# A change to a kernel

A Trainium2 kernel in raw Bass. Each change is traced through the code before it is run; then its result is given, and at the end why.

## The inputs

From the reference program:

~~~python
D_MODEL = 1024
BATCH = 1
SEQ = 256
DEPTH = 2
N_A_LAYERS = DEPTH // 2
N_B_LAYERS = DEPTH - N_A_LAYERS
M_HEADS = 4
M_DV = D_MODEL // M_HEADS
M_DK = M_DV // 2
M_CHUNK = 64
GATE_CAP = 15.0
M_QK_W = M_HEADS * M_DK
M_V_W = M_HEADS * M_DV
M_IN_COLS = 2 * M_QK_W + 2 * M_V_W + 2 * M_HEADS
M_SPLITS = [M_QK_W, 2 * M_QK_W, 2 * M_QK_W + M_V_W, 2 * M_QK_W + 2 * M_V_W, 2 * M_QK_W + 2 * M_V_W + M_HEADS]
A_HEAD_DIM = 64
A_Q_HEADS = D_MODEL // A_HEAD_DIM
A_KV_HEADS = 4
A_GROUP = A_Q_HEADS // A_KV_HEADS
WINDOW = 128
ROPE_DIM = A_HEAD_DIM // 4
ROPE_THETA = 500000.0
D_FF = 4 * D_MODEL
PLE_DIM = 256
LN_EPS = 1e-5
DEEPNORM_ALPHA = (2 * DEPTH) ** 0.25
DEEPNORM_BETA = (8 * DEPTH) ** -0.25
DEPTH_2 = 1
HEAD_DIM = 64
N_HEADS_NSA = 8
N_KV_NSA = 2
GROUP_NSA = N_HEADS_NSA // N_KV_NSA
N_HEADS_FOX = 8
MIX_WIDTH = (N_HEADS_NSA + N_HEADS_FOX) * HEAD_DIM
NSA_Q_W = N_HEADS_NSA * HEAD_DIM
NSA_KV_W = N_KV_NSA * HEAD_DIM
FOX_W = N_HEADS_FOX * HEAD_DIM
D_PLE = 256
def setup_inputs(seed=0):
    out = dict(first_inputs(seed))
    for name, value in second_inputs(seed + 1).items():
        if name != "x":
            out[name + "_2"] = value
    return out
def setup_inputs(seed=0):
    import zlib
    import numpy as np
    out = dict(_drawn_inputs(seed))
    spreads = {}
    factors = {'a_b_igate': 58.458,
     'a_head_norm_g': 8.0,
     'kv_b': 4.555,
     'b_b_q': 8.0,
     'b_sinks': 8.0,
     'ple_b_gate': 8.0,
     'ffn1_norm_2': 2.808,
     'q_norm_nsa_2': 4.938,
     'k_norm_cmp_2': 30.547,
     'k_norm_slc_2': 8.0,
     'k_norm_win_2': 8.0,
     'cmp_pos_k_2': 8.0,
     'cmp_pos_v_2': 25.809,
     'q_norm_fox_2': 4.44,
     'k_norm_fox_2': 3.766,
     'ffn2_norm_2': 4.224,
     'ple_gate_norm_2': 28.662,
     'ple_norm_2': 12.147,
     'out_norm_nsa_2': 3.624,
     'out_norm_fox_2': 3.8}
    for name, (base, spread) in spreads.items():
        noise = np.random.default_rng([zlib.crc32(name.encode()), seed]).standard_normal(out[name].shape)
        drawn = base * np.exp(spread * noise) if base else spread * noise
        out[name] = jnp.asarray(drawn.astype(out[name].dtype))
    for name, factor in factors.items():
        out[name] = (out[name] * factor).astype(out[name].dtype)
    return out
~~~

## The kernel

This version passes the check below. Parts that the changes do not touch are left out, as marked.

~~~python
import math
from contextlib import ExitStack
import numpy as np
import concourse.bass as bass
from concourse import mybir
F32 = mybir.dt.float32
F32R = mybir.dt.float32r
BF16 = mybir.dt.bfloat16
I32 = mybir.dt.int32
ALU = mybir.AluOpType
ACT = mybir.ActivationFunctionType
AX = mybir.AxisListType
P = 128
SEQ = 256
TT = SEQ // P
D = 1024
KT = D // P
BANK = 512
# ... lines 19 to 25 left out
HD = 64
# ... lines 27 to 30 left out
D_FF, D_FF_2 = 4096, 2816
# ... lines 32 to 39 left out
class Signal:
    def __init__(self, sem):
        self.sem, self.total = sem, 0
class Chain:
    def __init__(self, eng, steps):
        self.eng, self.steps = eng, steps
# ... lines 46 to 70 left out
def plan_weights(a):
# ... lines 72 to 75 left out
    def cols(w, n0, n1):
# ... lines 77 to 99 left out
    def ple(gate, proj):
# ... lines 101 to 115 left out
    half = lambda i: slice(4 * i, 4 * i + 4)
# ... lines 117 to 127 left out
    half = lambda i: slice(4 * i, 4 * i + 4)
# ... lines 129 to 145 left out
    slot_of, after, last, usual = [], [], None, []
# ... lines 147 to 156 left out
def parts_of(K, n):
    if K.slot_of[n] is None:
        return K.early_high[:, :], K.early_low[:, :]
    return K.wh[:, K.slot_of[n], :], K.wl[:, K.slot_of[n], :]
# ... lines 161 to 188 left out
def split_high(K, act, n):
    if n < len(K.loads):
# ... lines 191 to 194 left out
        K.nc.scalar.activation(parts_of(K, n)[0][:, 0:w], K.ring[:, n % SLOTS, 0:w], ACT.Copy).then_inc(K.high_ready, 2)
def split_low(K, dve, n):
    if n < len(K.loads):
# ... lines 198 to 200 left out
        K.nc.vector.tensor_tensor(low[:, 0:w], K.ring[:, n % SLOTS, 0:w], high[:, 0:w].bitcast(F32),
                                  ALU.subtract).then_inc(K.low_ready, 2)
# ... lines 203 to 206 left out
def split_half_high(K, act, n, j):
    if n < len(K.loads) and half_of(load_size(K, n), j):
# ... lines 209 to 211 left out
        elif n == 0 or lo == 0:
            act.wait_ge(K.slot_loaded[n % SLOTS], 16 * sum(len(K.loads[m]) for m in range(n % SLOTS, n + 1, SLOTS)))
            if K.part_after[n] is not None:
                act.wait_ge(K.load_used, K.part_after[n] + 1)
        K.nc.scalar.activation(parts_of(K, n)[0][:, lo:hi], K.ring[:, n % SLOTS, lo:hi], ACT.Copy).then_inc(
            K.high_ready, 2 if lo == 0 and j == 1 else 1)
def split_half_low(K, dve, n, j):
    if n < len(K.loads) and half_of(load_size(K, n), j):
# ... lines 220 to 222 left out
        K.nc.vector.tensor_tensor(low[:, lo:hi], K.ring[:, n % SLOTS, lo:hi], high[:, lo:hi].bitcast(F32),
                                  ALU.subtract).then_inc(K.low_ready, 2 if lo == 0 and j == 1 else 1)
def split_ahead(K, eng, name, n):
    (split_high if name == "act" else split_low)(K, eng, n + AHEAD)
def weights_here(K, pe, n, half=1):
    pe.wait_ge(K.low_ready, 2 * n + 1 + half)
def product(K, out, x, w, start, stop):
    nc = K.nc
    nc.tensor.matmul(out, x[0], w[0], start=start, stop=False)
    nc.tensor.matmul(out, x[0], w[1], start=False, stop=False)
    return nc.tensor.matmul(out, x[1], w[0], start=False, stop=stop)
# ... lines 234 to 238 left out
    return K.nc.tensor.matmul(out, x[1], w[0], start=False, stop=stop)
def refill(K, sp, first, count):
    for n in range(first + AHEAD, first + AHEAD + count):
        if n < len(K.loads):
            sp.wait_ge(K.low_ready, 2 * n + 2)
            load_weights(K, sp, n + SLOTS)
# ... lines 245 to 261 stand in the diff
    w = [x.rearrange("p (g k n) -> p k g n", g=g, k=KT // 2) for x in parts_of(K, n)]
    xs = lambda k: [x[:, half * KT // 2 + k, t * P:(t + 1) * P] for x in K.xT]
    pe.wait_ge(K.high_turned.sem, high)
    for k in range(KT // 2):
        if gated and k == 0 or not gated and k % 2 == 0:
            weights_here(K, pe, n, 1 if gated else k // 2)
        product_high(K, out, xs(k), [x[:, k, :, :] for x in w], half == 0 and k == 0)
    pe.wait_ge(K.low_turned.sem, low)
    for k in range(KT // 2):
        mm = product_low(K, out, xs(k), [x[:, k, :, :] for x in w], half == 1 and k == KT // 2 - 1)
    return mm
def up_rows(K, pe, c, q, first):
    out = K.psum[:, 4 + q, :]
    for half in range(2):
        w = [joined(x, KT // 2, BANK) for x in parts_of(K, first + half)]
        for k in range(KT // 2):
            if k % 2 == 0:
                weights_here(K, pe, first + half, k // 2)
            xs = [x[:, half * KT // 2 + k, :] for x in K.xT]
            for j in range(2):
                cols = slice((2 * q + j) * P, (2 * q + j + 1) * P)
                fresh = half == 0 and k == 0 and j == 0
                done = half == 1 and k == KT // 2 - 1 and j == 1
                mm = product(K, out[:, j * SEQ:(j + 1) * SEQ], [w[0][:, k, cols], w[1][:, k, cols]], xs, fresh, done)
        if q == 1:
# ... lines 287 to 292 stand in the diff
    npair = jt // 2
    nd = loads_of(jt, D)
    first = K.next_load
    up_load = lambda c: first + (0 if c == 0 else 2 + (c - 1) * (2 + nd))
    down_load = lambda c: first + 2 + c * (2 + nd) + (2 if c + 1 < count else 0)
    total = count * (2 + nd)
# ... lines 299 to 308 stand in the diff
    emb_load, emb_fill0, emb_took0 = K.next_load, K.filled.total, K.act_took.total
    if embedding:
        K.filled.total += 2 * TT - 1
        K.act_took.total += 2 * TT
# ... lines 313 to 316 left out
    x_high0, x_low0, x_rows0, rstd0 = high0, low0, K.rows_ready.total, K.rstd_ready.total
    rows_planned(K, rows)
    def sums(eng, t, h):
        if t == 0:
            eng.wait_ge(K.sums_ready.sem, sums0 + 1)
# ... lines 322 to 329 stand in the diff
        if t == 0:
            eng.wait_ge(K.filled.sem, fill0 + c + 1)
        else:
            eng.wait_ge(K.load_used, up_load(c) + 2)
    def steps():
# ... lines 335 to 345 stand in the diff
                if down_load(c) + i + 1 < first + total:
                    yield ("split", down_load(c) + i)
# ... lines 348 to 353 left out
        refill(K, sp, first, total + embedding)
    @block.tensor
# ... lines 356 to 394 stand in the diff
                weights_here(K, pe, n, j % (jt // nd))
            if t == 0 and j % 2 == 0:
                pe.wait_ge(K.low_turned.sem, low0 + npair * c + j // 2 + 1)
            w = weight_parts(K, n)[0]
            for h in range(2):
                mm = product(K, K.psum[:, 2 * t + h, :], [x[:, c % 2, j, t * P:(t + 1) * P] for x in hidT],
                             [part[:, j % (jt // nd), h * BANK:(h + 1) * BANK] for part in w],
                             False, c == count - 1 and j == jt - 1)
            if t == 1 and (j + 1) % (jt // nd) == 0:
                mm.then_inc(K.load_used, 1)
            elif t == 0 and c == count - 1 and j == jt - 1:
                mm.then_inc(K.sums_ready.sem, 1)
        def embedding_piece(t, h):
# ... lines 408 to 416 left out
            mm.then_inc(K.load_used if i == 2 * TT - 1 else K.filled.sem, 1)
        def own(step, *args):
# ... lines 419 to 423 left out
            elif step == "free" and embedding:
                i, = args
# ... lines 426 to 433 stand in the diff
                    pe.wait_ge(K.low_turned.sem, low0 + npair * c + j // 2 + 1)
                w = weight_parts(K, n)[0]
                for t in range(TT):
                    for h in range(2):
                        mm = product(K, K.psum[:, 2 * t + h, :],
                                     [x[:, c % 2, j, t * P:(t + 1) * P] for x in hidT],
                                     [part[:, j % (jt // nd), h * BANK:(h + 1) * BANK] for part in w],
                                     c == 0 and j == 0, False)
                if (j + 1) % (jt // nd) == 0:
                    mm.then_inc(K.load_used, 1)
        for t in range(TT):
            up(0, t)
        for c in range(count):
            if c + 1 < count:
                up(c + 1, 0)
                turn_hidden(c)
                up(c + 1, 1)
            if c == count - 1 or gated and c == count - 2:
# ... lines 452 to 458 stand in the diff
        follow.pe(pe, own)
    @block.scalar
    def _(act):
        for step, *args in steps():
            if step == "split":
                split_ahead(K, act, "act", *args)
            elif step == "hidden":
                c, t = args
                up_ready(act, c, t)
                if c >= 1:
# ... lines 469 to 479 stand in the diff
                    else:
                        act.wait_ge(K.turned.sem, turned0 + npair * c + q + 1)
                    if c >= 2:
                        act.wait_ge(K.load_used, down_load(c - 2) + nd)
                    nc.scalar.activation(hidT[0][:, c % 2, 2 * q:2 * q + 2, :],
                                         hidden_pair(c, q).rearrange("p (j n) -> p j n", j=2),
                                         ACT.Copy).then_inc(K.high_turned.sem, 1)
        def own(step, *args):
            if step == "copy":
                t, h = args
                i = 2 * t + h
                if i == 2 * TT - 1:
                    act.wait_ge(K.load_used, emb_load + 1)
                else:
                    act.wait_ge(K.filled.sem, emb_fill0 + i + 1)
                nc.scalar.activation(K.e[:, t, h * BANK:(h + 1) * BANK], K.psum[:, emb_bank[i], :],
                                     ACT.Copy).then_inc(K.act_took.sem, 1)
        follow.act(act, own)
    @block.vector
    def _(dve):
        for step, *args in steps():
            if step == "split":
                split_ahead(K, dve, "dve", *args)
# ... lines 503 to 519 stand in the diff
                    dve.wait_ge(K.high_turned.sem, high0 + npair * c + q + 1)
                    at = (slice(None), c % 2, slice(2 * q, 2 * q + 2), slice(None))
                    nc.vector.tensor_tensor(hidT[1][at],
                                            hidden_pair(c, q).rearrange("p (j n) -> p j n", j=2),
                                            hidT[0][at].bitcast(F32), ALU.subtract).then_inc(K.low_turned.sem, 1)
        follow.dve(dve)
    @block.gpsimd
    def _(pool):
# ... lines 528 to 534 stand in the diff
        self.scaled = column is not None
        self.marks, self.row_loads = {}, list(K.row_loads)
        self.region, K.region = K.region, None
        self.stat0, self.rstd0 = K.stat_ready.total, K.rstd_ready.total
        self.rows0, self.square0 = K.rows_ready.total, K.square_ready.total
        self.turned0, self.high0, self.low0 = K.turned.total, K.high_turned.total, K.low_turned.total
        self.lead_load = K.next_load
        if kind == "layer":
            K.stat_ready.total += TT
            K.rows_ready.total += 2 * TT
        if kind == "root":
            K.rows_ready.total += 2 * TT if step is not None else 0
            K.square_ready.total += 2 * TT
        if kind != "plain":
            K.rstd_ready.total += TT
        K.turned.total += 2 * TT
        K.high_turned.total += 2 * TT
        K.low_turned.total += 2 * TT
        K.led = lead is not None
# ... lines 554 to 563 left out
    def dve(self, dve, own=None):
        K, nc = self.K, self.K.nc
# ... lines 566 to 570 left out
        for step, *args in self.order():
            if step == "update":
# ... lines 573 to 575 left out
                if self.kind == "layer":
                    if self.ready_x:
                        m = nc.vector.tensor_tensor(K.z[:, t, s], K.x[:, t, s], K.psum[:, 2 * t + h, :], ALU.add)
                    else:
                        m = nc.vector.scalar_tensor_tensor(K.z[:, t, s], K.x[:, t, s], ALPHA, K.psum[:, 2 * t + h, :],
# ... lines 581 to 587 stand in the diff
                step_done(("update", t, h))
                nc.vector.bn_stats(K.bn[:, t, h, :], K.z[:, t, h * BANK:(h + 1) * BANK]).then_inc(
                    marked((step, t, h)), 1)
            elif step == "spread":
# ... lines 592 to 595 left out
                nc.vector.tensor_scalar(K.stat[:, t, 1:2], K.stat[:, t, 1:2], LN_EPS, None,
                                        ALU.add).then_inc(K.stat_ready.sem, 1)
            elif step == "centre":
# ... lines 599 to 603 left out
                nc.vector.scalar_tensor_tensor(K.z[:, t, s], K.z[:, t, s], K.stat[:, t, 0:1], K.rows[:, self.gain, s],
                                               ALU.subtract, ALU.mult).then_inc(marked((step, t, h)), 1)
            elif step == "normal":
# ... lines 607 to 612 left out
                nc.vector.scalar_tensor_tensor(K.x[:, t, s], K.z[:, t, s], K.rstd[:, t:t + 1],
                                               K.rows[:, self.shift, s], ALU.mult, ALU.add).then_inc(
                                                   K.rows_ready.sem, 1)
            elif step == "low":
                t, h = args
                dve.wait_ge(K.high_turned.sem, self.high0 + 2 * t + h + 1)
# ... lines 619 to 623 left out
                m.then_inc(K.low_turned.sem, 1)
# ... lines 625 to 630 left out
        K, nc = self.K, self.K.nc
# ... lines 632 to 652 left out
    def pe(self, pe, own=None):
        K, nc = self.K, self.K.nc
        for step, *args in self.order():
            if step == "turn":
# ... lines 657 to 660 left out
                for k in range(KT // 2):
                    kk = h * KT // 2 + k
# ... lines 663 to 665 left out
            elif step == "lead":
                half, = args
                where, gated = self.lead
# ... lines 669 to 677 left out
        K, nc = self.K, self.K.nc
# ... lines 679 to 969 left out
def after_ffn1():
# ... lines 971 to 1034 left out
def after_ffn2():
# ... lines 1036 to 1090 left out
def rotate_both(K, ch, x, table=1, done=None):
# ... lines 1092 to 1116 left out
class Units:
    def __init__(self, K, units, groups, probs, probsT, banks, turn_bank, value_bank, by_act):
        self.K, self.units, self.groups, self.n = K, units, groups, len(units)
        self.probs, self.probsT = probs, probsT
        self.banks, self.turn_bank, self.value_bank, self.by_act = banks, turn_bank, value_bank, by_act
        self.sc0, self.ms0, self.pr0 = K.scores_ready.total, K.masked_scores.total, K.probs_ready.total
        self.kp0, self.tu0 = K.probs_kept.total, K.probs_turned.total
        self.ac0, self.vc0 = K.act_turned.total, K.dve_turned.total
        self.va0, self.og0, self.za0 = K.values_ready.total, K.group_out.total, K.z_added.total
        K.z_added.total += sum(x["add"] for x in groups)
        same = lambda i: [j for j in range(i) if banks[j] == banks[i]]
        self.prior = [same(i)[-1] if same(i) else None for i in range(self.n)]
        self.filled = [u["fill"] is not None and p is not None for u, p in zip(units, self.prior)]
        self.mw0 = K.mask_written.total
        K.mask_written.total += sum(self.filled)
        for signal in (K.scores_ready, K.masked_scores, K.probs_ready, K.probs_turned, K.values_ready):
            signal.total += self.n
        K.probs_kept.total += self.kept(self.n)
        K.act_turned.total += sum(by_act)
        K.dve_turned.total += self.n - sum(by_act)
        K.group_out.total += self.n // 4
# ... lines 1138 to 1149 left out
        K, nc, u = self.K, self.K.nc, self.units[i]
# ... lines 1151 to 1175 left out
        K, nc, u = self.K, self.K.nc, self.units[i]
# ... lines 1177 to 1187 left out
        K, nc, u = self.K, self.K.nc, self.units[i]
# ... lines 1189 to 1199 left out
        K, nc, u = self.K, self.K.nc, self.units[i]
# ... lines 1201 to 1214 left out
        K, nc, u = self.K, self.K.nc, self.units[i]
# ... lines 1216 to 1224 left out
        K, nc, u = self.K, self.K.nc, self.units[i]
# ... lines 1226 to 1229 left out
        K, nc, u = self.K, self.K.nc, self.units[i]
# ... lines 1231 to 1239 left out
        K, nc = self.K, self.K.nc
# ... lines 1241 to 1246 left out
        K, nc = self.K, self.K.nc
# ... lines 1248 to 1251 left out
        K, nc, u = self.K, self.K.nc, self.units[i]
# ... lines 1253 to 1259 left out
        K, nc = self.K, self.K.nc
# ... lines 1261 to 1269 left out
        K, nc = self.K, self.K.nc
# ... lines 1271 to 1287 left out
            dve.wait_ge(K.z_added.sem, self.za0 + sum(x["add"] for x in self.groups[:g + 1]))
class Input:
    def __init__(self, K, src, buf):
        self.K, self.src, self.buf = K, src, buf
        self.turned0, self.high0, self.low0 = K.input_turned.total, K.input_high.total, K.input_low.total
        for signal in (K.input_turned, K.input_high, K.input_low):
            signal.total += PLE // P
        K.p_loads += 1
        self.loads = K.p_loads
    def sp(self, sp):
        K = self.K
        sp.dma_start(self.buf[:, :, :], self.src.rearrange("(t p) d -> p t d", p=P)).then_inc(K.p_loaded, 16)
    def pe(self, pe):
        K, nc = self.K, self.K.nc
# ... lines 1302 to 1310 left out
        K, nc = self.K, self.K.nc
# ... lines 1312 to 1315 left out
        K, nc = self.K, self.K.nc
# ... lines 1317 to 1320 left out
class OutProduct:
    def __init__(self, K, first, stat=None):
        self.K, self.first, self.sums0 = K, first, K.sums_ready.total
        self.stat = stat or stationary(K.xT)
        K.sums_ready.total += 3
    def ready(self, eng, t, h):
# ... lines 1327 to 1330 left out
    def step(self, pe, load, t, k, low=None):
        K, n = self.K, self.first + load
        weights_here(K, pe, n, k)
        kk = 2 * load + k
# ... lines 1335 to 1344 left out
        K, n = self.K, self.first + load
# ... lines 1346 to 1358 left out
        K, n = self.K, self.first + load
# ... lines 1360 to 1371 left out
def sink_mixer(K, a, tail):
    nc = K.nc
    first = K.next_load
    K.next_load += 10
    led, K.led = K.led, False
# ... lines 1377 to 1380 left out
    x_high0, x_low0, logit0 = K.high_turned.total, K.low_turned.total, K.logits_ready.total
# ... lines 1382 to 1394 left out
    for g in range(4):
# ... lines 1396 to 1404 left out
        groups.append(dict(z=K.z[:, :, 256 * g:256 * (g + 1)].rearrange("p t (h d) -> p t h d", d=HD), gate=None,
                           add=False))
# ... lines 1407 to 1409 left out
    K.region = K.values_ready.sem, at.va0 + len(units)
# ... lines 1411 to 1785 left out
def nsa_mixer(K, a, tail):
    nc = K.nc
    first = K.next_load
    K.next_load += 21
    led, K.led = K.led, False
    assert led
    x_high0, x_low0, rstd0 = K.high_turned.total, K.low_turned.total, K.rstd_ready.total
# ... lines 1793 to 1796 left out
    PARTS_OF = [(640, N_KV, 1), (0, N_Q, 0), (896, N_KV, 2), (0, FOX, 3), (512, FOX, 4)]
# ... lines 1798 to 1806 left out
    hid0, hturn0, hT0 = K.cmp_hid_ready.total, K.cmp_turned.total, K.cmp_hidT_ready.total
# ... lines 1808 to 1843 left out
    for kind, t in kinds:
# ... lines 1845 to 1874 left out
    K.region = K.values_ready.sem, at.va0 + len(units)
# ... lines 1876 to 2707 left out
def mlstm_mixer(K, a, tail):
    nc = K.nc
    H, W = M_HEADS, 3 * P
    first = K.next_load
# ... lines 2712 to 2719 left out
    K.col_of, n = {}, 0
    for name, vec in lists:
        K.col_of[name] = n
        n += vec.shape[0] // P
    K.n_cols = n
    K.small_loads = len(lists) + 9
# ... lines 2726 to 2731 left out
    K.region = K.values_ready.sem, H
# ... lines 2733 to 2737 left out
        return sum(len(mlstm_gated(K, b, s)) for b in range(c + 1) for s in range(TT) if (b, s) <= (c, t))
# ... lines 2739 to 2934 left out
    def _(pe):
# ... lines 2936 to 2938 left out
        for step, *args in steps():
            if step == "dense":
                c, half, t, ks = args
                n = first + 2 * c + half
                width = mlstm_width(c)
# ... lines 2944 to 2966 left out
                for k in ks:
                    kk = 4 * half + k
                    if k % 2 == 0:
                        weights_here(K, pe, n, k // 2)
                    if c == 1:
                        for j in range(2):
                            cols = slice((2 * t + j) * P, (2 * t + j + 1) * P)
# ... lines 2974 to 2983 left out
            elif step == "xturn":
# ... lines 2985 to 2990 left out
                for j in range(2):
                    for t in range(TT):
                        kk = 2 * pair + j
# ... lines 2994 to 3069 left out
            elif step == "zturn":
# ... lines 3071 to 3074 left out
                for k in range(4):
                    kk = 4 * part + k
# ... lines 3077 to 3104 left out
    def _(act):
# ... lines 3106 to 3108 left out
        for step, *args in steps():
# ... lines 3110 to 3173 left out
            elif step == "zturn":
# ... lines 3175 to 3178 left out
                for k in range(4):
                    kk = 4 * part + k
# ... lines 3181 to 3188 left out
    def _(dve):
        ch = Chain(dve, K.dve_step)
        S, G = K.mstat, K.gates
# ... lines 3192 to 3203 left out
        for step, *args in steps():
# ... lines 3205 to 3296 left out
            elif step == "zturn":
                t, part = args
                dve.wait_ge(K.z_high.sem, 2 * part + t + 1)
                for k in range(4):
                    kk = 4 * part + k
# ... lines 3302 to 3311 left out
        def select(made, out, src, pattern, base, mult, fill, op=ALU.is_ge):
# ... lines 3313 to 3387 left out
    for which, shift in ((1, 0.25), (2, 0.0)):
# ... lines 3389 to 3400 left out
def embed(K, tail, gate_bias=None, gain=None, rows={}, parts=()):
    nc = K.nc
    first = K.next_load
# ... lines 3404 to 3406 left out
    x_high0, x_low0 = K.high_turned.total, K.low_turned.total
# ... lines 3408 to 3444 left out
    def _(pe):
        def gate_piece(h, half, t, i, c=None):
            cols = slice(0, BANK) if c is None else slice(c * BANK // 2, (c + 1) * BANK // 2)
# ... lines 3448 to 3450 left out
            for k in (2 * i, 2 * i + 1):
                kk = half * KT // 2 + k
# ... lines 3453 to 3518 left out
    def _(dve):
# ... lines 3520 to 3531 left out
        def gated(h, t, c=None):
# ... lines 3533 to 3535 left out
            nc.vector.tensor_tensor(K.x[:, t, s], K.x[:, t, s], K.z[:, t, s], ALU.add).then_inc(K.updated.sem, 1)
# ... lines 3537 to 3574 left out
def build(nc, a, out):
    K = Kit()
    K.nc = nc
    with ExitStack() as ctx:
        def sb(name, shape, dt=F32):
            return ctx.enter_context(nc.sbuf_tensor(name, shape, dt))
        def sem(name):
            return ctx.enter_context(nc.semaphore(name))
        K.ring = sb("ring", [P, SLOTS, SLOT])
# ... lines 3584 to 3590 stand in the diff
                  for i, name in enumerate(("hidT_high", "hidT_low"))]
        K.z = sb("z", [P, TT, D])
        K.rows = sb("rows", [P, ROWS, D])
        K.psum = ctx.enter_context(nc.psum_tensor("psum", [P, NBANK, BANK], F32))
        K.ident = sb("ident", [P, P])
        K.sel = K.spare[:, 4 * SEQ:4 * SEQ + FOX * P].rearrange("p (f n) -> p f n", f=FOX)
        K.sel16 = sb("sel16", [P, FOX, P], BF16)
        K.fox16 = sb("fox16", [P, SEQ], BF16)
        K.fox_mid = sb("fox_mid", [FOX, SEQ], BF16)
        K.fox_rest = sb("fox_rest", [FOX, SEQ])
        K.ones = sb("ones", [P, SEQ])
        K.minus_half = sb("minus_half", [P, 32])
        K.causal = sb("causal", [P, SEQ])
        K.window = sb("window", [P, SEQ])
        K.cmp_mask = sb("cmp_mask", [P, TT, N_CMP])
        K.cmp_keep = sb("cmp_keep", [P, TT, N_CMP])
        K.inv_freq = sb("inv_freq", [P, HALF])
        K.cols = sb("cols", [P, 80])
        K.positions = sb("positions", [P, TT], I32)
        K.index = sb("index", [P, TT], I32)
        K.pos_f = sb("pos_f", [P, 2 * TT])
        K.angle = sb("angle", [P, 5, 2 * TT * HALF])
        K.cos_sin = sb("cos_sin", [P, 2, 2 * TT * HALF])
        K.rot = sb("rot", [P, 4, A_Q_HEADS, HALF])
        K.gate_bias = sb("gate_bias", [P, 3])
        K.sinks = sb("sinks", [P, A_Q_HEADS])
# ... lines 3617 to 3622 stand in the diff
        K.mstat = sb("mstat", [P, 5, TT * M_HEADS])
        K.u_col = sb("u_col", [P, TT * M_HEADS])
        K.exp_m = sb("exp_m", [P, TT * M_HEADS])
        K.neg_max = sb("neg_max", [P, 64])
        K.sums = sb("sums", [P, 64])
        K.recip = sb("recip", [P, 8])
        K.head_ms = sb("head_ms", [P, TT, 3, 28])
        arena_at = (nc.sbuf_base + 31) // 32 * 32
# ... lines 3631 to 3637 stand in the diff
            view = arena[0:rows, at:at + n]
            names = "abcd"[:len(shape)]
            return view.rearrange(f"p ({' '.join(names)}) -> p {' '.join(names)}",
                                  **dict(zip(names, shape))) if len(shape) > 1 else view
        K.hid = cut(0, P, 2, TT, 512)
        K.hid_flat = cut(0, P, TT, D)
        K.rel = cut(2048, P, TT, 512)
        K.scratch = cut(3072, P, TT, D)
        K.e = K.scratch
        K.p = cut(5120, P, TT, PLE)
        flat = [h[:, :, :, :].rearrange("p b j n -> p (b j n)") for h in K.hidT]
        K.pT = [sb("pT_high", [P, PLE // P, SEQ], F32R), sb("pT_low", [P, PLE // P, SEQ], F32R)]
        K.qk = cut(0, P, TT, D)
        K.h_raw = cut(0, P, TT, M_HEADS, M_DV + 1)
        K.o = cut(2056, P, TT, D + 8)
        K.qkT = cut(4120, P, 2 * M_HEADS, SEQ)
        K.v_ext = cut(6168, P, TT, M_HEADS, M_DV + 1)
        K.decayed = cut(8224, P, 2, 3 * P)
        z_flat = K.z[:, :, :].rearrange("p t d -> p (t d)")
        K.zT = [h[:, 0, :, :] for h in K.hidT]
        K.decay = z_flat[:, 6 * P:12 * P].rearrange("p (b n) -> p b n", b=2)
        K.gates = K.rows[0:FOX, 2:4, :].rearrange("p r n -> p (r n)").rearrange("p (g n) -> p g n", g=8)
        SK = SEQ + 8
        QA_W = (A_Q_HEADS + A_KV_HEADS) * HD
        K.uqa = cut(0, P, TT, 1024)
        K.uqf = cut(2048, P, TT, 1024)
        K.uv2 = cut(4096, P, TT, VW)
        K.attT2 = cut(5696, P, 16, SEQ)
        K.keys2 = cut(5696 + 4 * SEQ, P, 4, 2, SEQ)
        K.keysF = K.spare[:, 0:8 * SEQ].rearrange("p (j a n) -> p j a n", j=4, a=2)
        K.probsT2 = cut(0, P, 2, 512)
        K.group_tmp2 = cut(1024, P, 512)
# ... lines 3670 to 3703 left out
        K.sink_share = sb("sink_share", [P, 32])
        K.turned = Signal(sem("turned"))
# ... lines 3706 to 3711 stand in the diff
        K.logits_ready = Signal(sem("logits_ready"))
        K.gate_ready = Signal(sem("gate_ready"))
        K.updated = Signal(sem("updated"))
        K.high_turned = Signal(sem("high_turned"))
        K.low_turned = Signal(sem("low_turned"))
# ... lines 3717 to 3781 left out
        K.load_used = sem("load_used")
# ... lines 3783 to 3796 left out
        K.loads, K.early = plan_weights(a)
        K.slot_of, K.part_after = plan_parts(K)
# ... lines 3799 to 3806 stand in the diff
        first_embedding = embed(K, plain(after_embed_0), gate_bias=0, rows={2: a["b_b_o"][0], 3: a["mix_ln_g"][1]},
              parts=[(1, 0, a["kv_b"][0:256]), (1, 256, a["b_b_q"][0][0:768])])
# ... lines 3809 to 3817 stand in the diff
        with nc.Block(no_gpsimd_drain=True) as block:
            @block.sync
# ... lines 3820 to 3865 left out
~~~

## The check

Each version is built for the chip and then run in the instruction-level simulator with its race detector on. The run must end, and the outputs must be finite and agree with the reference within bounds. A version can fail by a data race, a semaphore race, a deadlock, NaN or inf, wrong values, a read of memory that it has not written, or a refusal by the build. The simulator fills memory that was never written with NaN and refuses most reads of bytes that still belong to an earlier tile.

## Change 1, to the kernel above

~~~diff
--- before.py
+++ after.py
@@ -245,17 +245,6 @@
 def tile_order(h):
     order = [(half, t) for half in range(2) for t in range(TT)]
     return order if h == 0 else sorted(order, key=lambda item: item[1])
-def up_half(K, pe, where, gated, n, half, t):
-    g = 2 if gated else 1
-    out = K.psum[:, where, :].rearrange("p (g n) -> p g n", g=g)
-    w = [x.rearrange("p (g k n) -> p k g n", g=g, k=KT // 2) for x in parts_of(K, n)]
-    for k in range(KT // 2):
-        kk = half * KT // 2 + k
-        if gated and k == 0 or not gated and k % 2 == 0:
-            weights_here(K, pe, n, 1 if gated else k // 2)
-        mm = product(K, out, [x[:, kk, t * P:(t + 1) * P] for x in K.xT], [x[:, k, :, :] for x in w],
-                     kk == 0, kk == KT - 1)
-    return mm
 def up_half_turned(K, pe, where, gated, n, half, t, high, low):
     g = 2 if gated else 1
     out = K.psum[:, where, :].rearrange("p (g n) -> p g n", g=g)
@@ -287,6 +276,26 @@
             mm.then_inc(K.load_used, 1)
         elif half == 1:
             mm.then_inc(K.filled.sem, 1)
+def gated_bank(q, g):
+    return 6 - 2 * q + g
+def gated_rows(K, pe, q, first):
+    nc = K.nc
+    cols = slice(q * P, (q + 1) * P)
+    for half in range(2):
+        w = [x.rearrange("p (g k n) -> p k g n", g=2, k=KT // 2) for x in parts_of(K, first + half)]
+        weights_here(K, pe, first + half)
+        for k in range(KT // 2):
+            kk = half * KT // 2 + k
+            for g in range(2):
+                out = K.psum[:, gated_bank(q, g), :]
+                nc.tensor.matmul(out.rearrange("p (a n) -> p a n", a=2), w[0][:, k, g, cols], K.xT_both[:, :, kk, :],
+                                 start=kk == 0, stop=False)
+                mm = nc.tensor.matmul(out[:, 0:SEQ], w[1][:, k, g, cols], K.xT[0][:, kk, :], start=False,
+                                      stop=kk == KT - 1)
+        if q == 1:
+            mm.then_inc(K.load_used, 1)
+        elif half == 1:
+            mm.then_inc(K.filled.sem, 1)
 def feed_forward(K, count, width, gated, tail, embedding=False, rows={}):
     nc = K.nc
     jt = width // P
@@ -299,10 +308,18 @@
     fill0, act0, hid0 = K.filled.total, K.act_took.total, K.hidden_ready.total
     turned0, high0, low0 = K.turned.total, K.high_turned.total, K.low_turned.total
     hid, rel, hidT = K.hid, K.rel, K.hidT
+    gadd0, scaled0, silu0 = K.gates_added.total, K.gate_scaled.total, K.gate_silu.total
+    diag0, spread0 = K.rstd_diagonal.total, K.rstd_spread.total
+    if gated:
+        K.gates_added.total += TT * (count - 1)
+        K.gate_scaled.total += TT * (count - 1)
+        K.gate_silu.total += TT * (count - 1)
+        K.rstd_diagonal.total += TT
+        K.rstd_spread.total += 2
     K.filled.total += count
     K.act_took.total += TT * count
     K.hidden_ready.total += TT * count
-    K.turned.total += npair * (count if gated else 1)
+    K.turned.total += npair
     K.high_turned.total += npair * count
     K.low_turned.total += npair * count
     K.next_load += total
@@ -322,8 +339,12 @@
         else:
             eng.wait_ge(K.load_used, first + total)
     follow = tail(sums)
-    bank_of = lambda c, q: 6 + (npair * c + q) % 2
+    bank_of = lambda c, q: 2 if gated else 6 + (npair * c + q) % 2
     up_bank = lambda c, t: 0 if led and c == 0 and t == 0 else 4 + t
+    diagonal = rel[:, :, BANK // 2:BANK // 2 + P]
+    row = K.causal
+    def gated_rows_halves(q):
+        return [K.psum[:, gated_bank(q, 0):gated_bank(q, 1) + 1, i * SEQ:(i + 1) * SEQ] for i in range(2)]
     def hidden_pair(c, q):
         return hid[:, c % 2, q, 0:BANK] if c >= 1 and not gated else K.psum[:, bank_of(c, q), :]
     def up_ready(eng, c, t):
@@ -335,11 +356,14 @@
         yield from [("split", up_load(0)), ("hidden", 0, 0), ("split", up_load(0) + 1), ("hidden", 0, 1)]
         for c in range(count):
             if c + 1 < count:
-                yield from [("split", up_load(c + 1)), ("hidden", c + 1, 0)]
-            if c + 1 < count:
-                yield ("parts", c)
-            if c + 1 < count:
-                yield from [("split", up_load(c + 1) + 1), ("hidden", c + 1, 1)]
+                if gated and c >= 1:
+                    yield ("silu", c)
+                yield ("split", up_load(c + 1))
+                if gated and c >= 1:
+                    yield ("product", c)
+                yield from [("hidden", c + 1, 0), ("parts", c), ("split", up_load(c + 1) + 1), ("hidden", c + 1, 1)]
+            if gated and c == count - 2:
+                yield from [("silu", c + 1), ("product", c + 1)]
             for i in range(nd):
                 if c == count - 2 and i == nd - 1:
                     yield ("parts", c + 1)
@@ -356,39 +380,46 @@
     def _(pe):
         def up(c, t):
             if c >= 1:
-                if gated:
-                    pe.wait_ge(K.hidden_ready.sem, hid0 + TT * (c - 1) + t + 1)
+                if gated and c >= 2:
+                    pe.wait_ge(K.gates_added.sem, gadd0 + TT * (c - 2) + t + 1)
+                elif gated and t == 1:
+                    pe.wait_ge(K.hidden_ready.sem, hid0 + TT)
+                elif gated:
+                    pass
                 else:
                     pe.wait_ge(K.act_took.sem, act0 + TT * (c - 1) + t + 1)
             if led and c == 0 and t == 0:
                 return
-            if c >= 1 and not gated:
-                up_rows(K, pe, c, t, up_load(c))
+            if c >= 1:
+                if gated:
+                    gated_rows(K, pe, t, up_load(c))
+                else:
+                    up_rows(K, pe, c, t, up_load(c))
                 return
             for half in range(2):
                 n = up_load(c) + half
-                if c == 0:
-                    mm = up_half_turned(K, pe, up_bank(c, t), gated, n, half, t, x_high0 - 1 + half, x_low0 - 1 + half)
-                else:
-                    mm = up_half(K, pe, up_bank(c, t), gated, n, half, t)
+                mm = up_half_turned(K, pe, up_bank(c, t), gated, n, half, t, x_high0 - 1 + half, x_low0 - 1 + half)
                 if t == 1:
                     mm.then_inc(K.load_used, 1)
                 elif half == 1:
                     mm.then_inc(K.filled.sem, 1)
         def turn_hidden(c):
-            if c >= 1 and not gated:
+            if c >= 1:
                 return
             pe.wait_ge(K.hidden_ready.sem, hid0 + TT * (c + 1))
             for q in range(npair):
-                i = npair * c + q
-                if i >= 2:
-                    pe.wait_ge(K.low_turned.sem, low0 + i - 1)
                 for j in range(2):
                     for t in range(TT):
                         tr = nc.tensor.transpose(K.psum[:, bank_of(c, q), (2 * j + t) * P:(2 * j + t + 1) * P],
                                                  hid[:, c % 2, t, (2 * q + j) * P:(2 * q + j + 1) * P],
                                                  K.ident[:, :])
                 tr.then_inc(K.turned.sem, 1)
+            if gated:
+                for t in range(TT):
+                    pe.wait_ge(K.rstd_diagonal.sem, diag0 + t + 1)
+                    mm = nc.tensor.matmul(K.psum[:, 3, t * P:(t + 1) * P], K.ones[:, 0:P], diagonal[:, t, :],
+                                          start=True, stop=True)
+                mm.then_inc(K.rstd_spread.sem, 1)
         def down_piece(c, t, j):
             n = down_load(c) + j * nd // jt
             if t == 0:
@@ -426,8 +457,6 @@
                 pe.wait_ge(K.act_took.sem, emb_took0 + i + 1)
         def down(c):
             for j in range(jt):
-                if c == count - 2 and j == jt // 2:
-                    turn_hidden(c + 1)
                 n = down_load(c) + j * nd // jt
                 weights_here(K, pe, n, j % (jt // nd))
                 if j % 2 == 0:
@@ -452,7 +481,6 @@
                 for j in range(jt):
                     down_piece(c, 0, j)
                     if c == count - 2 and j == jt - 1:
-                        turn_hidden(c + 1)
                         down_piece(c, 1, 0)
             else:
                 down(c)
@@ -469,11 +497,33 @@
                     act.wait_ge(K.hidden_ready.sem, hid0 + TT * (c - 1) + t + 1)
                 elif gated:
                     act.wait_ge(K.rstd_ready.sem, rstd0 - TT + t + 1)
+                if c >= 1 and gated:
+                    nc.scalar.activation(rel[:, t, 0:BANK].rearrange("p (g n) -> p g n", g=2), gated_rows_halves(t)[1],
+                                         ACT.Copy).then_inc(K.act_took.sem, 1)
+                    continue
                 nc.scalar.activation(rel[:, t, 0:width], K.psum[:, up_bank(c, t), 0:width],
                                      ACT.Silu if gated else ACT.Relu,
                                      scale=K.rstd[:, t:t + 1] if gated else 1.0).then_inc(K.act_took.sem, 1)
+            elif step == "silu":
+                c, = args
+                for q in range(TT):
+                    act.wait_ge(K.gate_scaled.sem, scaled0 + TT * (c - 1) + q + 1)
+                    nc.scalar.activation(rel[:, q, 0:SEQ], hid[:, c % 2, q, 0:SEQ],
+                                         ACT.Silu).then_inc(K.gate_silu.sem, 1)
+            elif step == "product":
+                pass
+            elif gated and args[0] >= 1:
+                c, = args
+                act.wait_ge(K.hidden_ready.sem, hid0 + TT * (c + 1))
+                if c >= 2:
+                    act.wait_ge(K.load_used, down_load(c - 2) + nd)
+                nc.scalar.activation(hidT[0][:, c % 2, 0:2, :], hid[:, c % 2, :, 0:SEQ],
+                                     ACT.Copy).then_inc(K.high_turned.sem, 1)
             else:
                 c, = args
+                if gated:
+                    act.wait_ge(K.rstd_spread.sem, spread0 + 1)
+                    nc.scalar.activation(row[:, :], K.psum[:, 3, 0:SEQ], ACT.Copy).then_inc(K.rstd_spread.sem, 1)
                 for q in range(npair):
                     if c >= 1 and not gated:
                         act.wait_ge(K.hidden_ready.sem, hid0 + TT * c + q + 1)
@@ -503,17 +553,46 @@
             elif step == "hidden":
                 c, t = args
                 dve.wait_ge(K.act_took.sem, act0 + TT * c + t + 1)
+                if gated and c == 0:
+                    nc.vector.tensor_scalar(K.half_rstd[:, t:t + 1], K.rstd[:, t:t + 1], 0.5, None, ALU.mult)
+                    nc.vector.tensor_scalar(diagonal[:, t, :], K.ident[:, :], K.rstd[:, t:t + 1], None,
+                                            ALU.mult).then_inc(K.rstd_diagonal.sem, 1)
                 if c >= 3 and not gated:
                     dve.wait_ge(K.high_turned.sem, high0 + npair * (c - 2) + t + 1)
-                elif c >= 2:
-                    dve.wait_ge(K.turned.sem, turned0 + npair * (c - 1))
-                if gated:
-                    nc.vector.scalar_tensor_tensor(hid[:, c % 2, t, 0:width], K.psum[:, up_bank(c, t), width:2 * width],
-                                                   K.rstd[:, t:t + 1], rel[:, t, 0:width], ALU.mult,
-                                                   ALU.mult).then_inc(K.hidden_ready.sem, 1)
+                elif c == 2:
+                    dve.wait_ge(K.turned.sem, turned0 + npair)
+                if gated and c >= 1:
+                    both = hid[:, c % 2, t, 0:BANK]
+                    if c >= 3:
+                        dve.wait_ge(K.high_turned.sem, high0 + npair * (c - 1))
+                    nc.vector.tensor_tensor(both.rearrange("p (g n) -> p g n", g=2), gated_rows_halves(t)[0],
+                                            rel[:, t, 0:BANK].rearrange("p (g n) -> p g n", g=2),
+                                            ALU.add).then_inc(K.gates_added.sem, 1)
+                    if c == 1 and t == 0:
+                        dve.wait_ge(K.rstd_spread.sem, spread0 + 2)
+                    dve.wait_ge(K.gates_added.sem, gadd0 + TT * (c - 1) + t + 1)
+                    nc.vector.tensor_tensor(both[:, 0:SEQ], both[:, 0:SEQ], row[:, :],
+                                            ALU.mult).then_inc(K.gate_scaled.sem, 1)
+                elif gated:
+                    nc.vector.tensor_tensor(hid[:, c % 2, t, 0:width], K.psum[:, up_bank(c, t), width:2 * width],
+                                            rel[:, t, 0:width], ALU.mult).then_inc(K.hidden_ready.sem, 1)
                 else:
                     nc.vector.tensor_tensor(hid[:, c % 2, t, 0:width], rel[:, t, 0:width], rel[:, t, 0:width],
                                             ALU.mult).then_inc(K.hidden_ready.sem, 1)
+            elif step == "product":
+                c, = args
+                for q in range(TT):
+                    dve.wait_ge(K.gate_silu.sem, silu0 + TT * (c - 1) + q + 1)
+                    nc.vector.tensor_tensor(hid[:, c % 2, q, 0:SEQ], rel[:, q, 0:SEQ], hid[:, c % 2, q, SEQ:2 * SEQ],
+                                            ALU.mult).then_inc(K.hidden_ready.sem, 1)
+            elif step == "silu":
+                pass
+            elif gated and args[0] >= 1:
+                c, = args
+                dve.wait_ge(K.high_turned.sem, high0 + npair * c + 1)
+                nc.vector.tensor_tensor(hidT[1][:, c % 2, 0:2, :], hid[:, c % 2, :, 0:SEQ],
+                                        hidT[0][:, c % 2, 0:2, :].bitcast(F32),
+                                        ALU.subtract).then_inc(K.low_turned.sem, 1)
             else:
                 c, = args
                 for q in range(npair):
@@ -528,7 +607,9 @@
         follow.pool(pool)
     return block
 class Tail:
-    def __init__(self, K, kind, ready, order, gain=None, shift=None, step=None, column=None, lead=None, ready_x=False):
+    def __init__(self, K, kind, ready, order, gain=None, shift=None, step=None, column=None, lead=None, ready_x=False,
+                 by_rstd=False):
+        self.by_rstd = by_rstd
         self.ready_x, self.order = ready_x, order
         self.K, self.kind, self.ready, self.lead = K, kind, ready, lead
         self.gain, self.shift, self.step, self.column = gain, shift, step, column
@@ -581,7 +662,8 @@
                                                            ALU.mult, ALU.add)
                     m.then_inc(marked((step, t, h)), 1)
                 else:
-                    nc.vector.scalar_tensor_tensor(K.x[:, t, s], K.psum[:, 2 * t + h, :], self.step, K.x[:, t, s],
+                    by = K.half_rstd[:, t:t + 1] if self.by_rstd else self.step
+                    nc.vector.scalar_tensor_tensor(K.x[:, t, s], K.psum[:, 2 * t + h, :], by, K.x[:, t, s],
                                                    ALU.mult, ALU.add).then_inc(K.rows_ready.sem, 1)
             elif step == "stats":
                 t, h = args
@@ -3584,7 +3666,8 @@
         K.wh = sb("wh", [P, PARTS, SLOT], F32R)
         K.wl = sb("wl", [P, PARTS, SLOT], F32R)
         K.x = sb("x", [P, TT, D])
-        K.xT = [sb("xT_high", [P, KT, SEQ], F32R), sb("xT_low", [P, KT, SEQ], F32R)]
+        K.xT_both = sb("xT", [P, 2, KT, SEQ], F32R)
+        K.xT = [K.xT_both[:, i, :, :] for i in range(2)]
         shared = (nc.sbuf_base + 31) // 32 * 32
         K.spare = sb("spare", [P, 2 * HIDT])
         K.hidT = [nc.alloc_sbuf_tensor_at(name, [P, 2, 4, SEQ], F32R, offset=shared + 4 * i * HIDT)
@@ -3617,6 +3700,7 @@
         K.head_gain = sb("head_gain", [P, 6, HD])
         K.stat = sb("stat", [P, TT, 6])
         K.rstd = sb("rstd", [P, TT])
+        K.half_rstd = sb("half_rstd", [P, TT])
         K.bn = sb("bn", [P, TT, 2, 6])
         K.bn8 = sb("bn8", [P, TT * M_HEADS, 6])
         K.mean_var = sb("mean_var", [P, TT * M_HEADS, 2])
@@ -3631,7 +3715,6 @@
         arena = sb("arena", [P, ARENA])
         K.early_high, K.early_low = [nc.alloc_sbuf_tensor_at(name, [P, SLOT], F32R, offset=arena_at + 4 * (EARLY + i * SLOT))
                                      for i, name in enumerate(("early_high", "early_low"))]
-        print('SBUF', nc.sbuf_base, arena_at)
         def cut(at, rows, *shape):
             n = int(np.prod(shape))
             assert at + n <= ARENA, (at, n)
@@ -3706,6 +3789,11 @@
         K.act_took = Signal(sem("act_took"))
         K.dve_took = Signal(sem("dve_took"))
         K.filled = Signal(sem("filled"))
+        K.gates_added = Signal(sem("gates_added"))
+        K.gate_scaled = Signal(sem("gate_scaled"))
+        K.gate_silu = Signal(sem("gate_silu"))
+        K.rstd_diagonal = Signal(sem("rstd_diagonal"))
+        K.rstd_spread = Signal(sem("rstd_spread"))
         K.hidden_ready = Signal(sem("hidden_ready"))
         K.sums_ready = Signal(sem("sums_ready"))
         K.rows_ready = Signal(sem("rows_ready"))
@@ -3799,8 +3887,8 @@
         to_ffn, to_gated, to_rest = (0, False), (0, True), (0, False)
         layer = lambda order, gain, shift, lead=None, ready_x=False: lambda ready: Tail(
             K, "layer", ready, order, gain, shift, lead=lead, ready_x=ready_x)
-        root = lambda order, col, step=None, lead=None: lambda ready: Tail(
-            K, "root", ready, order, step=step, column=K.col_of[col], lead=lead)
+        root = lambda order, col, step=None, lead=None, by_rstd=False: lambda ready: Tail(
+            K, "root", ready, order, step=step, column=K.col_of[col], lead=lead, by_rstd=by_rstd)
         plain = lambda order: lambda ready: Tail(K, "plain", ready, order, lead=to_rest)
         first_mixer = mlstm_mixer(K, a, layer(after_mlstm, 0, 1, lead=to_ffn))
         first_mlp = feed_forward(K, D_FF // 512, 512, False, layer(after_mlp_0, 2, 3, lead=to_rest), True, {0: a["ple_b_gate"][0]})
@@ -3809,9 +3897,9 @@
         sinks = sink_mixer(K, a, layer(after_sinks, 3, 1, to_ffn, True))
         second_mlp = feed_forward(K, D_FF // 512, 512, False, layer(after_mlp_1, 0, 1, lead=to_rest), True, {1: a["mlp_ln_b"][1], 2: a["ple_b_gate"][1]})
         second_embedding = embed(K, root(after_embed_1, "ffn1", lead=to_gated), gate_bias=2)
-        ffn1 = feed_forward(K, D_FF_2 // 256, 256, True, root(after_ffn1, "mix", 0.5, to_rest))
+        ffn1 = feed_forward(K, D_FF_2 // 256, 256, True, root(after_ffn1, "mix", 0.5, to_rest, by_rstd=True))
         nsa = nsa_mixer(K, a, root(after_nsa, "ffn2", 1.0, to_gated))
-        ffn2 = feed_forward(K, D_FF_2 // 256, 256, True, root(after_ffn2, "ple", 0.5, to_rest), True, {0: a["ple_norm_2"][0]})
+        ffn2 = feed_forward(K, D_FF_2 // 256, 256, True, root(after_ffn2, "ple", 0.5, to_rest, by_rstd=True), True, {0: a["ple_norm_2"][0]})
         last_embedding = embed(K, None, gain=0)
         stages = (first_mixer, first_mlp, first_embedding, sinks, second_mlp,
                   second_embedding, ffn1, nsa, ffn2, last_embedding)
~~~

### Trace

1. Hunks in order.
- `up_half` goes; `gated_bank` and `gated_rows` arrive: q=0 takes banks 6,7, q=1 takes banks 4,5.
- `feed_forward` totals: five new signals; `K.turned` grows by npair only.
- `bank_of` is 2 when gated; `diagonal` is a slice of `rel`; `row = K.causal`.
- `steps()` gains "silu" and "product".
- PE: waits in `up` change; `turn_hidden` serves c=0 only and gains two diagonal matmuls into bank 3; the calls for the last chunk go.
- ACT: `rel[:, t, 0:BANK]` copies, silu, straight high parts, row copy.
- DVE: `half_rstd`, diagonal, add, scale, product, low parts.
- `Tail`: `by_rstd`. Allocation: `xT_both`, `half_rstd`, five semaphores. Both gated calls pass `by_rstd=True`.

2. Numbers. D_FF_2 // 256 = 11 chunks, jt = 2, npair = 1. A gated up load holds 2*4*256 = 2048 columns; taking a slot of that size, a down load of 2*1024 also fills one, so nd = 1. Loads run up0 = first, first+1; up1 = first+2, first+3; down0 = first+4.

3. `gated_rows` arithmetic. The stationary `w[0][:, k, g, cols]` is 128 by 128 and the moving `K.xT_both[:, :, kk, :]` is 2 by 256 = 512 columns, one full bank. High times high lands in 0:256, high times low in 256:512, and the second matmul adds low times high into 0:256. `start` occurs once per bank, at kk == 0, on the whole bank, so no other group's bits are cleared. Adding both halves gives the old three-term product, transposed. ACT copies half 1 and DVE adds half 0 with it, so only one PSUM tensor input enters the DVE instruction. This is legal.

4. Scaling. Chunk 0 forms silu(rstd*gate)*up without rstd on up. Later chunks multiply only the gate by `row`, apply silu, then multiply by unscaled up. The missing factor is per token, and the tail uses `K.half_rstd` = 0.5*rstd. A ones matrix times diag(rstd) puts rstd[n] in column n on every partition, which suits the turned layout. The algebra agrees.

5. Banks 6,7 and 4,5 on reuse. For c >= 2, `up` waits `gadd0 + TT * (c - 2) + t + 1`, the add of chunk c-1 for t; that add followed `act_took`, so both readers have finished. For c=1, t=1 it waits `hid0 + TT`, and ACT's reads of banks 4/5 precede that through `act_took`. For c=1, t=0 there is only `pass`; within this block chunk 0 no longer touches 6 or 7. Users in the previous stage's tail are on left-out lines.

6. Banks 2 and 3 against the sums. `down(0)` waits `low0 + npair * c + j // 2 + 1`, so DVE has read bank 2. The bank 3 copy into `row` is issued on ACT before the high part on its strict FIFO queue; DVE waits that high part, and PE waits DVE. That leads the row copy ahead of the sums.

7. `rstd_spread` has two incrementers: PE takes it to spread0+1, and ACT waits for that before its copy takes it to spread0+2. No wait can be met by the wrong one. DVE waits +2 before reading `row`.

8. `hid` reuse. c=2 rewrites hid[:, 0] after `turned0 + npair`; c=3 rewrites hid[:, 1] after `high0 + 2`, which is parts(1). The low-part reader is DVE itself, whose wait on `gates_added` in hidden(2, 1) comes after that read and before the rewrite. The silu step reads 0:256 after `gate_scaled`; the product follows `gate_silu`; the high part waits `hid0 + TT * (c + 1)`. A middle trip, c=5: `high0 + 4` is parts(3), the last reader of that half. Consistent.

9. Last trips. At c=9 the steps give silu 9, product 9, hidden (10,0), parts 9, hidden (10,1), silu 10, product 10, then parts 10 at i = nd-1 = 0. PE runs up(10,0), up(10,1), and the down pieces wait on `low_turned` of 9 and 10. No circular wait appears. The totals, 2*10 for the three gate signals, match.

10. Who else writes the diagonal bytes? `diagonal = rel[:, :, BANK // 2:BANK // 2 + P]` is columns 256:384. Chunk 0's ACT write is `rel[:, t, 0:width]`, columns 0:256, so that is disjoint. Chunk 1's write is `rel[:, t, 0:BANK]`, columns 0:512, which covers the diagonal.

11. Is that write ordered behind PE's read? PE runs up(0,0), up(0,1), up(1,0), `turn_hidden(0)`, up(1,1). The read `diagonal[:, t, :]` is at the end of `turn_hidden(0)`. ACT runs hidden(0,0), hidden(0,1), split(up_load(1)), hidden(1,0), parts(0).
- For t=1, `up_ready` waits `K.load_used` at up_load(1)+2, which up(1,1) raises after the diagonal matmuls. Closed.
- For t=0, it waits `fill0 + c + 1` = fill0+2, raised by the last matmul of up(1,0), before `turn_hidden(0)`. The second wait is `hid0 + TT * (c - 1) + t + 1` = hid0+1, raised by DVE's chunk 0 product. Neither follows the matmul reading `diagonal[:, 0, :]`.
- ACT's wait on `rstd_spread` is in parts(0), after this write.

12. Could split(up_load(1)) supply the order? It may wait `load_used` for the previous holder of its part slot. With more part slots than AHEAD, that holder is at most load first+1, used up in up(0,1), before the read. The planner and the constants are left out, so an unusual plan cannot be excluded, but the step order (a split, then the hidden of the same t) fits such a plan.

13. Effect. Once up(1,0) ends, ACT may overwrite rel[:, 0, 256:384] with correction terms while PE still issues four transposes ahead of the first diagonal matmul. The Trainium skill's overview page calls unsynchronised concurrent access to the same memory a real hazard. A late read would also spoil rstd for the first 128 tokens.

14. `row = K.causal`: the first gated block overwrites the causal mask before `nsa_mixer`. Whether that mixer reads it is on left-out lines, so this stays open.

15. Remaining: `half_rstd` and the diagonal are written after `act_took`, itself after `rstd_ready`; the tail reads `half_rstd` on DVE, behind DVE's own waits on `gates_added`. `half_rstd` adds 8 bytes per partition, and `xT_both` replaces two equal tensors.

16. Weighing. The bank and count checks close. The unordered pair in step 11, the ACT write of rel[:, 0, 0:512] against the PE read of diagonal[:, 0, :], is met in chunk 1 of the first gated block, before any wrong output could be compared. The forecast is a data race, with wrong values through `K.causal` a lesser possibility.

Verdict before the run: it fails with a data race (chance of passing: 10 in 100).

### Result

The version failed with a data race.

~~~text
RaceCondition: Single-core race (core 0)
WRITE(arena) without proper synchronization with prior op READ(arena) which is PE instruction #3623, but this WRITE is only synchronized with PE instructions through #3618.
Prior Instruction I-4936 :  PE Matmult wait:S[rstd_diagonal]>=1 out=[dt.float32@psum_set+1536:[[4096, 128], [1, 128]]] in=[dt.float32@arena_set+2304:[[9888, 128], [1, 128]], dt.float32@ones_set:[[256, 128], [1, 128]]] start_tensor_calc=True stop_tensor_calc=True tile_size=(128, 128) tile_position=(0, 0) 
Current Instruction I-9256 : ACT Activation wait:S[hidden_ready]>=33 out=[dt.float32@arena_set+2048:[[9888, 128], [1, 512]]] in=[dt.float32@psum_set+3328:[[4096, 128], [512, 2], [1, 256]], 0, 1, 0] func=ActivationFunctionType.Copy  update:S[act_took]++1
~~~

## Trying a fix

Step 11 found this: I-4936 is the PE read of `diagonal[:, 0, :]`, #3623; I-9256 is chunk 1's ACT copy into `rel[:, 0, 0:BANK]`, synchronised only through #3618. ACT needs PE's `rstd_spread` increment before that copy; waiting there keeps the buffers unchanged.

~~~diff
--- before.py
+++ after.py
@@ -499,4 +499,6 @@
                     act.wait_ge(K.rstd_ready.sem, rstd0 - TT + t + 1)
                 if c >= 1 and gated:
+                    if c == 1 and t == 0:
+                        act.wait_ge(K.rstd_spread.sem, spread0 + 1)
                     nc.scalar.activation(rel[:, t, 0:BANK].rearrange("p (g n) -> p g n", g=2), gated_rows_halves(t)[1],
                                          ACT.Copy).then_inc(K.act_took.sem, 1)
~~~

PE raises `rstd_spread` on the second diagonal matmul, so the wait covers both reads. PE reaches it after `up(1, 0)`, needing only chunk 0's `hidden_ready` and `rstd_diagonal`, which precede ACT's new wait; no circle forms. ACT's own increment still comes later, so counts hold. The remaining risk is `row = K.causal`: if `nsa_mixer` still reads that mask, wrong values or another race could now show. That risk is material but less likely than a pass. Chance of passing: 66 in 100.

The patched version passed the check.

The run confirms that ACT's wait on `rstd_spread` closes the reported race, with no deadlock and with `row = K.causal` in place; the patched version was not run on a chip. It cures the fault. It gives up the overlap of chunk 1's first `rel` copy with `turn_hidden(0)`, and waits for both diagonal matmuls where t = 0 needs the first. An increment on that one would do, if the waits for later counts of `rstd_spread` and the signal's total were raised to match.

## Why change 1 failed

The rule is the code's own waits plus the Trainium skill's overview: engines run in parallel, and unsynchronised access to one memory is a real hazard. Before the change a gated block's `rel` had no PE reader; DVE read it, and the next chunk's ACT write waited for `hidden_ready`, which followed that read. A chip could be harmed: an early copy replaces the diagonal before PE reads it (not run).

The trace in hindsight. The forecast was right, and by the true cause. Steps 10, 11 and 13 decided it and hold.

Step 12 rested on the left-out split waits and planner; the message settles it, since the split gave the ACT write no order behind the diagonal read. Step 2's nd = 1 also leaned on unprinted slot sizes. Step 14's `row = K.causal` doubt concerns left-out readers: the patched version keeps that line and passes, so it breaks nothing there that the check sees. The users of banks 6 and 7 before the block, open in step 5, likewise raised nothing in the patched version.

To carry over. When a temporary is placed in columns of a buffer that a later write covers, check that this write is ordered behind every reader of the temporary, for each t separately. Here the same change placed the temporary and widened the write.
